# A change to a kernel

A Trainium2 kernel in Tile. Each change is traced through the code before it is run; then its result is given, and at the end why.

## The inputs

From the reference program:

~~~python
D_MODEL = 1024
BATCH = 1
SEQ = 512
DEPTH = 2
GRID_W = 64
CTX_LEN = 256
HEAD_DIM = 64
A_HEADS = 8
A_KV_HEADS = 2
A_WINDOW = 128
A_BLOCK = 128
B_HEADS = 8
NA_ROWS = 8
NA_COLS = 16
QA_W = A_HEADS * HEAD_DIM
KVA_W = A_KV_HEADS * HEAD_DIM
QKVB_W = B_HEADS * HEAD_DIM
EVEN_SPLITS = (QA_W, QA_W + KVA_W, QA_W + 2 * KVA_W, QA_W + 2 * KVA_W + QKVB_W, QA_W + 2 * KVA_W + 2 * QKVB_W)
EVEN_IN = QA_W + 2 * KVA_W + 3 * QKVB_W
EVEN_OUT = (A_HEADS + B_HEADS) * HEAD_DIM
C_HEADS = 16
C_Q_RANK = 384
C_KV_RANK = 256
C_NOPE = 64
C_ROPE = 32
C_V = 64
C_IN = C_Q_RANK + C_KV_RANK + C_ROPE
C_OUT = C_HEADS * C_V
Q_BLOCK = 128
D_FF = 4 * D_MODEL
N_EVEN = (DEPTH + 1) // 2
N_ODD = DEPTH // 2
ROPE_THETA = 10000.0
NORM_EPS = 1e-6
NEG_INF = -1e30
kernel_name = 'hybrid_prefix_dit_block'
~~~

The reference program's inputs, by name, type and shape:

~~~text
x: float32 [1, 512, 1024]
c: float32 [1, 1024]
ctx: float32 [1, 256, 1024]
c_ctx: float32 [1024]
ada_w: float32 [2, 1024, 6144]
ada_b: float32 [2, 6144]
norm_mix: float32 [2, 1024]
norm_mlp: float32 [2, 1024]
mlp_w1: float32 [2, 1024, 4096]
mlp_w2: float32 [2, 4096, 1024]
e_w_in: float32 [1, 1024, 2304]
e_w_out: float32 [1, 1024, 1024]
a_q_norm: float32 [1, 64]
a_k_norm: float32 [1, 64]
a_sink: float32 [1, 8]
b_q_norm: float32 [1, 64]
b_k_norm: float32 [1, 64]
b_rpb: float32 [1, 8, 15, 31]
o_w_in: float32 [1, 1024, 672]
o_qa_norm: float32 [1, 384]
o_kva_norm: float32 [1, 256]
o_w_uq: float32 [1, 384, 1536]
o_w_ukv: float32 [1, 256, 2048]
o_qn_nope: float32 [1, 64]
o_qn_rope: float32 [1, 32]
o_kn_nope: float32 [1, 64]
o_kn_rope: float32 [1, 32]
o_w_out: float32 [1, 1024, 1024]
~~~

## The kernel

This version passes the check below. Parts that the changes do not touch are left out, as marked.

~~~python
from collections import defaultdict
from contextlib import ExitStack
import numpy as np
import concourse.bass as bass
import concourse.tile as tile
from concourse import mybir
from concourse._compat import with_exitstack
F32 = mybir.dt.float32
F32R = mybir.dt.float32r
BF16 = mybir.dt.bfloat16
AF = mybir.ActivationFunctionType
ALU = mybir.AluOpType
# ... lines 13 to 15 left out
NT = NL + NCX
# ... lines 17 to 156 left out
class Side:
    def __init__(self, clock, g):
        self.clock, self.g = clock, g
        self.wants = next(g, None)
    def step(self, force=False):
        if self.wants is None:
            return False
        est = begins(self.clock, self.wants)
        if not force and (est is None or est > self.clock.t["pe"] + 0.1):
            return False
        self.wants = next(self.g, None)
        return True
    def finish(self):
        while self.step(True):
            pass
# ... lines 172 to 227 left out
):
    nc = tc.nc
    ctx.enter_context(tc.manual_schedule())
    ck = Clock()
    pe, act, dve, pool = (Engine(e, n, ck) for e, n in (
        (nc.tensor, "pe"), (nc.scalar, "act"), (nc.vector, "dve"), (nc.gpsimd, "pool")))
    sp = Engine(nc.sync, "sp", ck)
# ... lines 235 to 241 left out
    def area(tag):
        return big if tag in ("A", "B", "x") else late
    def ring(p, tag, n, shape, dtype=F32):
        return Ring(ck, p, [f"{tag}{i}" for i in range(n)], shape, dtype)
    def banks(*ids):
        return Ring(ck, pp, [f"b{i}" for i in ids], [128, 512])
# ... lines 248 to 254 left out
    sqs, qgs = lazy("sq", 2, [128, NT]), lazy("qg", 5, [128, NT])
# ... lines 256 to 291 left out
    class Weights:
# ... lines 293 to 307 left out
        def pump(self, force=False, eng=None):
            while self.loaded and self.his.ready() is not None and (
                    force or ck.done(self.loaded[0][0]) <= ck.t["pe"]):
# ... lines 311 to 330 left out
    def pick(n, psum):
        a = ck.t["act"] + 0.19 + n / 1200
        d = ck.t["dve"] + 0.07 + n / (960 if psum else 1920)
# ... lines 334 to 340 left out
    def pick2(n):
        d = ck.t["dve"] + 0.07 + n / 960
        p = ck.t["pool"] + 0.3 + 2.3 * n / 1000
# ... lines 344 to 438 left out
    def ada_stream(bank, mring, rows_, parts):
        steps = [(layer, j, e, k) for layer, j in parts for e in range(2) for k in range(8)]
        W.spare = 1
        yield [lambda: len(W.raws.free) > 0]
        nxt = ada_load(W.raws, *steps[0])
        ps = None
        for i, (layer, j, e, k) in enumerate(steps):
            raw = nxt
            yield [raw] + ([bank] if ps is None else [])
            if ps is None:
                ps = bank.get(f"ada_ps{layer}{j}")
            ada_mm(ps, e, k, raw)
            W.raws.put(raw)
            if i + 1 < len(steps):
                nxt = ada_load(W.raws, *steps[i + 1])
            if k == 7 and e == 1:
                yield [rows_]
                yield from ada_finish(ps, mring, rows_, layer, j)
                bank.put(ps)
                ps = None
        W.spare = 0
        W.load()
# ... lines 461 to 498 left out
    class Fold:
# ... lines 500 to 522 left out
        def stat(self):
# ... lines 524 to 531 left out
            self.r = qgs().get(f"fr_{self.name}")
# ... lines 533 to 539 left out
        def free(self):
            qgs().put(self.r)
# ... lines 542 to 614 left out
    def values(halves, M, O, P, PT, RB, sums):
        for hf in halves:
# ... lines 617 to 620 left out
            def pv(ci):
# ... lines 622 to 626 left out
                PT.put(pts.pop(ci))
            for ci in range(nch):
                kn, v, b0, nb, cs = hf.chunks[ci]
                w = nb * 128
                yield [M, PT] + hf.p
# ... lines 632 to 636 left out
                pts[ci] = PT.get(f"pt_{hf.name}{ci}")
# ... lines 638 to 669 left out
    def gemms(jobs, M):
        for job in jobs:
            yield [job.ready]
            yield from job.gemm(M)
            job.done = True
    def preps(jobs, M):
        for job in jobs:
# ... lines 677 to 679 left out
    def finishes(jobs, M):
        for job in jobs:
# ... lines 682 to 733 left out
    def square(dst, src):
        n = src.free_size()
        if ck.t["act"] + 0.19 + n / 1200 < ck.t["pool"] + 0.3 + 2.3 * n / 1000:
# ... lines 737 to 749 left out
    def mixer0(hh, hl, ap, oT):
        S, O, M, A = banks(0, 1, 2), banks(3), banks(4, 5, 6), banks(7)
        P = ring(ap, "P", 3, [128, 2, 648])
        PT = ring(ap, "PT", 3, [128, 512])
# ... lines 754 to 771 left out
        jobs, halves, named, finished = [], [], {}, []
# ... lines 773 to 936 left out
        jobs.append(kva)
        jobs += [Unit(u, [("q", 2, r_qa, None, 0)] * 2) for u in ("qa01", "qa23")]
# ... lines 939 to 982 left out
        def na_pair(i):
# ... lines 984 to 986 left out
            class KQ(Unit):
# ... lines 988 to 995 left out
                def prep(self, M):
                    if i == 0:
                        BT.free.append((ck.used(tab), "z1"))
                    yield [lambda: "toep" in box, BT]
                    box["b"] = BT.get(f"bt{i}")
                    for h in range(2):
                        bt = box["b"][:, h]
                        th = box["toep"][:, h * 480:h * 480 + 256].rearrange("p (r k j) -> p k r j", r=8, k=4)
                        for o0, k0, kn in ((0, 0, 4), (256, 1, 3), (448, 0, 3)):
                            v4 = lambda t: t[:, o0:o0 + kn * 64].rearrange("p (k r j) -> p k r j", k=kn, r=8)
                            pool.tensor_tensor(v4(bt), th[:, k0:k0 + kn], v4(nmask), op=ALU.add)
                    TO.put(box["toep"])
                    yield from super().prep(M)
            jobs.append(KQ(kn_, [("k", 3, None, g_kb, 8), ("q", 2, None, g_qb, 4)]))
            jobs.append(V(i, box))
            kk = lambda h: (named[kn_, 0][h], named[kn_, 0][2])
            q = lambda: named[kn_, 1]
            def cemit(blocks):
                def emit(h, c):
                    for b, n in enumerate(blocks):
                        qk(c[:, b, :], h, q(), n * 128, *kk(h), NL, NCX)
                return emit
            def local(f):
                def emit(h, s):
                    o, loc = 0, []
                    for b in range(2):
                        n = 2 * f + b
                        w = nkey[n]
                        qk(s[:, o:o + w], h, q(), n * 128, *kk(h), key0[n], w)
                        loc.append((s[:, o:o + w], b, w, box["b"][:, h, boff[n]:boff[n] + w]))
                        o += w
                    return loc
                return emit
            vs = lambda c, kn: LazyV(lambda h: box["v"][0:kn, c, 64 * h:64 * h + 64])
            ready = lambda: (kn_, 1) in named
            ctxc = [(128, vs(5 + c, 128), 0, 2, [c * 128] * 2) for c in range(2)]
            for f in range(2):
                ns = (2 * f, 2 * f + 1)
                chunks = list(ctxc)
                for c, (c0, kn) in enumerate(((0, 64), (64, 128), (192, 128), (320, 128), (448, 64))):
                    bl = [n for n in ns if key0[n] <= c0 and c0 + kn <= key0[n] + nkey[n]]
                    if bl:
                        chunks.append((kn, vs(c, kn), bl[0] - ns[0], len(bl), [256 + c0 - key0[n] for n in bl]))
                def dst(o, r, f=f):
                    d = oT[:, 4 + i, 0:NL].rearrange("p (r c j) -> p c r j", r=8, c=4)
                    v = lambda t: t.rearrange("p (c r j) -> p c r j", c=2, r=8)
                    dve.tensor_tensor(d[:, 2 * f:2 * f + 2], v(o), v(r), op=ALU.mult)
                def sdone(f=f):
                    if f == 1:
                        BT.put(box["b"])
                halves.append(Half(f"b{i}{f}", cemit(ns), [local(f)], chunks, dst, ready, sdone))
                halves[-1].vready = lambda: vn_ in named
            def dstc(o, r):
                dve.tensor_tensor(oT[:, 4 + i, NL:NT], o, r, op=ALU.mult)
            def sdonec():
                for ti in range(2):
                    for t in named[kn_, ti]:
                        QK.put(t)
            def vdonec():
                VF.put(box["v"])
                finished.append(4 + i)
            halves.append(Half(f"bc{i}", cemit((4, 5)), [], ctxc, dstc, ready, sdonec, vdonec))
            halves[-1].vready = lambda: vn_ in named
        for i in range(4):
            window_pair(i)
        for i in range(4):
            na_pair(i)
        wt = [W.take(f"kva_{j}") for j in range(2)]
        w = kva.weights(wt)
        six = banks(0, 1, 2, 3, 4, 5)
        ps = [six.get(f"g_kva{b}", [128, 256]) for b in range(6)]
        for k in range(8):
            for b in range(6):
                mm3t(ps[b], ha(k, b), w(k), k == 0, k == 7)
            if k == 3:
                W.release(wt[0])
        W.release(wt[1])
        for b in range(3):
            kva.evac(b, [ps[2 * b], ps[2 * b + 1]])
        dve.tensor_copy(wmask_b, wm)
        SQ.put(wm)
        kva.done = True
        turn = [0]
        weave(ck, [values(halves, M, O, P, PT, RB, SU), scores(halves, S, P, SU, 0, turn), scores(halves, S, P, SU, 1, turn), finishes(jobs, M), preps(jobs, M),
                   ada_stream(A, M, PT, [(0, 1), (0, 2)]), gemms(jobs[1:], M)])
    def mixer1(fold):
        S, O, M = banks(), banks(), banks(0, 1, 2, 3, 4, 5, 6, 7)
        def hand_over():
            yield [lambda: bool(lateP), M.need(4)]
            for r in (S, S, S, O):
                slot = min(M.free)
                M.free.remove(slot)
                r.free.append(slot)
        lr = big.tile([128, 2, 3072], F32R, tag="A", name="lr")
        kb = big.tile([128, 8, NT], F32R, tag="B", name="kb")
        zt = late.tile([128, 4096], F32, tag="oT1", name="zt")
        zq = zt[:, 0:1536].rearrange("p (k t) -> p k t", k=3)
        zkv = zt[:, 1536:3072].rearrange("p (k t) -> p k t", k=2)
        rope = zt[:, 3072:4096].rearrange("p (a t) -> p a t", a=2)
        act.dma_start(rope[64:96], rope96_in)
        tab = late.tile([128, 640], F32, tag="rope", name="ropeq")
        act.dma_start(tab, ropeq_in)
        qcos, qsin = tab[:, 0:128].rearrange("p (b d) -> p b d", b=4), tab[:, 128:].rearrange("p (x d) -> p x d", d=32)
        cq = tuple(lr[:, s, 0:1536].rearrange("p (k t) -> p k t", k=3) for s in range(2))
        ckv = tuple(lr[:, s, 1536:3072].rearrange("p (k t) -> p k t", k=2) for s in range(2))
        named, jobs, fins, halves, lateP = {}, [], [], [], {}
        sq_, qg_ = sqs(), qgs()
        R = slice(64, 96)
        a3 = (fold.hh, fold.hl)
        class Low(Wide):
            def __init__(self, name, k, nk, z, dst, gcol, rank, segs, sh):
                super().__init__(name, a3, segs)
                self.k, self.nk, self.z, self.dst, self.gcol, self.rank, self.sh = k, nk, z, dst, gcol, rank, sh
            def begin(self):
                yield [qg_]
                self.t, self.b = qg_.get(f"lt_{self.name}"), []
            def evac(self, ps, seg):
                fold.evac(ps, seg, self.t, self.b)
                z = self.z[:, self.k]
                for si, t0, n, o in seg[2]:
                    act.activation(z[:, t0:t0 + n], self.t[:, t0:t0 + n], AF.Identity, bias=self.b[0][:, si:si + 1])
            def finish(self, M):
                T = self.dst[0].shape[2]
                z = self.z[:, self.k]
                qg_.put(self.t)
                yield [sq_]
                sq = sq_.get(f"lsq_{self.name}")
                act.activation(sq[:, 0:T], z, AF.Square)
                if self.k == 0:
                    self.sh["acc"] = sq
                    return
                acc = self.sh["acc"]
                dve.tensor_tensor(acc[:, 0:T], acc[:, 0:T], sq[:, 0:T], op=ALU.add)
                sq_.put(sq)
                if self.k < self.nk - 1:
                    return
                yield [acc, M]
                st = M.get(f"lst_{self.name}", [128, 16])
                stats(st, acc, 0, 1, T // 128)
                sq_.put(acc)
                box = []
                yield from rsq([(st[:, 0:T // 128], 0, 1.0 / self.rank)], T // 128, self.name, box)
                M.put(st)
                for t0, n in SEG[:1 + (T == NT)]:
                    yield [box[0], M]
                    r = M.get(f"lr_{self.name}{t0}")
                    spread(r, box[0], t0, n)
                    for k in range(self.nk):
                        z = self.z[:, k, t0:t0 + n]
                        dve.scalar_tensor_tensor(z, z, gains_sb[:, self.gcol + k:self.gcol + k + 1], r[:, 0:n],
                                                 op0=ALU.mult, op1=ALU.mult)
                        split(self.dst[0][:, k, t0:t0 + n], self.dst[1][:, k, t0:t0 + n], z)
                    M.put(r)
                named[self.name] = True
        class Rot(Wide):
            def __init__(self):
                super().__init__("oi5", a3, fold.segs())
            def begin(self):
                yield [qg_]
                self.t, self.b = qg_.get("kr_t"), []
            def evac(self, ps, seg):
                fold.evac(ps, seg, self.t, self.b)
                for si, t0, n, o in seg[2]:
                    act.activation(self.t[R, t0:t0 + n], self.t[R, t0:t0 + n], AF.Identity,
                                   bias=self.b[0][R, si:si + 1])
            def gemm(self, M):
                yield from super().gemm(M)
                fold.free()
# ... lines 1164 to 1204 left out
        for k in range(2):
            jobs.append(Low(f"oi{3 + k}", k, 2, zkv, ckv, 10, 256, fold.segs(), {} if k == 0 else jobs[0].sh))
        lat_segs = [(256, 258, [(0, 256, 256, 0)], 256), (0, 256, [(0, 0, 256, 0)], None)]
        for k in range(3):
            jobs.append(Low(f"oi{k}", k, 3, zq, cq, 7, 384, lat_segs, {} if k == 0 else jobs[2].sh))
        fins += jobs
# ... lines 1211 to 1213 left out
        def mlapool():
# ... lines 1215 to 1219 left out
            lateP["PT"] = Slots([pc[:, 6 * NT + j * 512:6 * NT + (j + 1) * 512] for j in range(3)])
# ... lines 1221 to 1237 left out
        P, PT, Q = (SlotView(k) for k in ("P", "PT", "Q"))
# ... lines 1239 to 1377 left out
        for i in range(0, 8, 2):
# ... lines 1379 to 1381 left out
            jobs += trio
# ... lines 1383 to 1422 left out
        jobs[0].first(M, fold)
        weave(ck, [hand_over(), values(halves, M, O, P, PT, RB, SU), scores(halves, S, P, SU, 0, turn),
                   scores(halves, S, P, SU, 1, turn), finishes(fins, M), preps(jobs, M), gemms(jobs[1:], M)])
# ... lines 1426 to 1445 left out
    def mlp(M, layer, fold, xt, g, tags, side, nxt):
        T = fold.T
        segs = SEG[:1 + (T == NT)]
        def along():
            if side is not None:
                side.step()
        nf = None
        for c in range(4):
            uh = area(tags[0]).tile([128, 8, T], F32R, tag=tags[0], name=f"uh{layer}{c}")
            ul = area(tags[1]).tile([128, 8, T], F32R, tag=tags[1], name=f"ul{layer}{c}")
            for f in range(8):
# ... lines 1457 to 1474 left out
                r = qgs().get(f"r_{name}")
# ... lines 1476 to 1482 left out
                qgs().put(r)
# ... lines 1484 to 1488 left out
            for ms in ((0, 1), (2,), (3,), (4,), (5,), (6,), (7,)):
                wts = [W.take(f"w2_{layer}_{c}_{m}") for m in ms]
                if c == 3 and ms[0] == 0 and nxt is not None:
                    side.finish()
# ... lines 1493 to 1496 left out
                        for ps, (t0, n) in zip(pss[m], segs):
                            for k in ks:
                                mm3(ps[:, 0:n], tile8(wt)(k), cols((uh, ul), t0, n)(k), k == 0, k == 7)
                for wt in wts:
                    W.release(wt)
                for m in ms:
                    for si, (t0, n) in enumerate(segs):
                        add_res(xt, m, pss[m][si], g, t0, n, si)
                        M.put(pss[m][si])
                    if c == 3:
                        if nxt is None:
                            sp.dma_start(out[m * 128:(m + 1) * 128, :], xt[:, m, 0:NL])
                        else:
                            nf.put(m)
                    along()
        return nf
    hh = big.tile([128, 8, NT], F32R, tag="A", name="hh_a0")
    hl = big.tile([128, 8, NT], F32R, tag="B", name="hl_a0")
    allb = banks(0, 1, 2, 3, 4, 5, 6)
    with tc.tile_pool(name="az", bufs=1) as az:
        azr = Ring(ck, az, [f"az{i}" for i in range(16)], [128, 1024])
        azq = Ring(ck, az, [f"aq{i}" for i in range(3)], [128, NT])
        raws = [[ada_load(azr, 0, 0, e, k) for k in range(8)] for e in range(2)]
        W.load()
        silu()
        prepare_constants()
        acc = azq.get("nacc_a0")
        for k in range(8):
            sq = acc if k == 0 else azq.get(f"nsq_a0{k}")
            act.activation(sq, x_sb[:, k, :], AF.Square)
            if k:
                dve.tensor_tensor(acc, acc, sq, op=ALU.add)
                azq.put(sq)
        st = allb.get("nst_a0", [128, 16])
        stats(st, acc, 0, 1, 6)
        azq.put(acc)
        box = []
        run(rsq([(st[:, 0:6], 0, 1.0 / 1024)], 6, "a0", box))
        allb.put(st)
        rs = []
        for t0, n in SEG:
            r = allb.get(f"nr_a0{t0}")
            spread(r, box[0], t0, n)
            rs.append(r)
        for k in range(8):
            for r, (t0, n) in zip(rs, SEG):
                dve.tensor_tensor(x_sb[:, k, t0:t0 + n], x_sb[:, k, t0:t0 + n], r[:, 0:n], op=ALU.mult)
        for r in rs:
            allb.put(r)
        aps = allb.get("ada_ps00")
        for e in range(2):
            for k in range(8):
                ada_mm(aps, e, k, raws[e][k])
        run(ada_finish(aps, allb, azq, 0, 0))
        allb.put(aps)
        a, b = coefs(0, 0)
        for _ in range(2):
            W.pump(True, pool)
        for k in range(9):
            if k:
                dve.tensor_tensor(hl[:, k - 1, :], x_sb[:, k - 1, :], hh[:, k - 1, :].bitcast(F32), op=ALU.subtract)
            if k == 8:
                break
            for si, (t0, n) in enumerate(SEG):
                dve.tensor_scalar(x_sb[:, k, t0:t0 + n], x_sb[:, k, t0:t0 + n], a[:, k, si:si + 1], b[:, k, si:si + 1],
                                  op0=ALU.mult, op1=ALU.add)
            act.activation(hh[:, k, :], x_sb[:, k, :], AF.Copy)
    oT = big.tile([128, 8, NT], F32, tag="x", name="oT")
    ORDER = list(range(8))
    with tc.tile_pool(name="at0", bufs=1) as ap0:
        mixer0(hh, hl, ap0, oT)
    late = ctx.enter_context(tc.tile_pool(name="late", bufs=1))
    oh = big.tile([128, 8, NT], F32R, tag="A", name="oh0")
    ol = big.tile([128, 8, NT], F32R, tag="B", name="ol0")
    for k in ORDER:
        split(oh[:, k, :], ol[:, k, :], oT[:, k, :])
    x1 = big.tile([128, 8, NT], F32, tag="x", name="x1")
    for k in range(0, 8, 2):
        sp.dma_start(x1[:, k:k + 2, 0:NL], xv[:, k:k + 2])
        sp.dma_start(x1[:, k:k + 2, NL:NT], cv[:, k:k + 2])
# ... lines 1577 to 1583 stand in the diff
    oh1 = big.tile([128, 8, NL], F32R, tag="A", name="oh1")
    ol1 = late.tile([128, 8, NL], F32R, tag="C", name="ol1")
    for k in range(8):
        split(oh1[:, k, :], ol1[:, k, :], oT1[:, k, :])
    M = banks(0, 1, 2, 3, 4, 5, 6, 7)
    fold = Fold(M, x1, NL, coefs(1, 1), ("B", "D"), "m1")
    out_proj(M, (oh1, ol1), x1, gate(1, 0), SEG[:1], "oo", fold, list(range(8)))
    mlp(M, 1, fold, x1, gate(1, 1), ("A", "oT1"), None, None)
def _constants():
    f = np.float32
    ident = np.eye(128, dtype=f)
    perm = np.zeros((128, 32), f)
    for m in range(32):
        perm[64 + (m ^ 8), m] = 1
    t = np.arange(NL)
    row, col = t // 64, t % 64
    def table(dim):
        half = dim // 4
        inv = (f(10000.0) ** (-np.arange(half, dtype=f) / f(half))).astype(f)
        c, s = np.zeros((dim, NL), f), np.zeros((dim, NL), f)
        for p, pos in enumerate((row, col)):
            ang = pos.astype(f)[None, :] * inv[:, None]
            b = p * 2 * half
            c[b:b + half] = np.cos(ang)
            c[b + half:b + 2 * half] = np.cos(ang)
            s[b:b + half] = -np.sin(ang)
            s[b + half:b + 2 * half] = np.sin(ang)
        return np.stack([c, s], 1)
    def tokens(tab):
        return tab.reshape(tab.shape[0], 2, 4, 128).transpose(3, 1, 2, 0)
    t64, t32 = tokens(table(64)), tokens(table(32))
    rope = np.concatenate([t64[:, 0].reshape(128, 256), np.repeat(t64[:, 1][:, :, None], 4, 2).reshape(128, 1024)], 1)
    ropeq = np.concatenate([t32[:, 0].reshape(128, 128), np.repeat(t32[:, 1][:, :, None], 4, 2).reshape(128, 512)], 1)
    neg = f(-1e30)
    i, j = np.arange(128)[:, None], np.arange(128)[None, :]
    wmask = np.stack([np.where(j >= i, f(0), neg), np.where(j <= i, f(0), neg)], 1).astype(f)
    def nm(cb, k0, kn):
        m = np.zeros((8, 16, kn, 8, 8), f)
        for qi in range(16):
            c = 16 * cb + qi
            c0 = min(max(c - 8, 0), 48)
            for kg in range(kn):
                for kj in range(8):
                    kc = 8 * (k0 + kg) + kj
                    if not c0 <= kc < c0 + 16:
                        m[:, qi, kg, :, kj] = neg
        return m.reshape(128, kn * 64)
    nmask = np.concatenate([nm(1, 1, 4), nm(0, 0, 3), nm(3, 5, 3)], 1)
    return {"ident_in": ident, "perm_in": perm, "rope_in": rope, "ropeq_in": ropeq, "rope96_in": table(32),
            "wmask_in": wmask, "nmask_in": nmask}
def _tiles(w, c=128):
    k, n = w.shape
    return w.reshape(k // 128, 128, n // c, c).transpose(2, 1, 0, 3)
def _layout(i):
    def pad(v):
        return np.concatenate([v, np.zeros(128 - v.shape[0], v.dtype)])
    d = {}
    d["xT"] = i["x"][0].T
    d["ctxT"] = i["ctx"][0].T
    d["cc"] = np.stack([i["c"][0].reshape(8, 128).T, i["c_ctx"].reshape(8, 128).T], 2)
    d["ada_w"] = i["ada_w"]
    d["ada_b"] = i["ada_b"].reshape(2, 48, 128).transpose(2, 0, 1)
    d["norms"] = np.stack([i["norm_mix"].reshape(2, 8, 128), i["norm_mlp"].reshape(2, 8, 128)], 0).transpose(3, 0, 1, 2)
    d["mlp_w1"] = np.stack([_tiles(w) for w in i["mlp_w1"]])
    d["mlp_w2"] = np.stack([np.stack([_tiles(w[c * 1024:(c + 1) * 1024]) for c in range(4)]) for w in i["mlp_w2"]])
    t = _tiles(i["e_w_in"][0])
    units = [(4, 5), (0, 1), (2, 3)] + [(10 + j, 6 + j) for j in range(4)]
    d["e_w_in"] = np.stack([np.concatenate([t[a], t[b]], 2).reshape(128, 2, 4, 256).transpose(1, 0, 2, 3)
                            for a, b in units])
    d["e_w_v"] = t[14:18]
    d["e_w_out"] = _tiles(i["e_w_out"][0])
    two = lambda v: np.concatenate([v, v])
    kr = i["o_kn_rope"][0]
    cols = [two(i["a_q_norm"][0]), two(i["a_k_norm"][0]), two(i["b_q_norm"][0]), two(i["b_k_norm"][0]),
            two(i["o_kn_nope"][0]), pad(np.concatenate([i["o_qn_nope"][0], i["o_qn_rope"][0]])),
            np.concatenate([kr, kr, kr, kr])]
    cols += list(i["o_qa_norm"][0].reshape(3, 128)) + list(i["o_kva_norm"][0].reshape(2, 128))
    d["gains"] = np.stack(cols, 1)
    row = lambda v: np.broadcast_to(v.reshape(1, -1), (128, v.size))
    d["rows"] = np.concatenate([row(i["a_q_norm"]), row(i["a_k_norm"]), row(i["o_qn_rope"]), row(i["a_sink"])], 1)
# ... lines 1664 to 1692 left out
~~~

## The check

Each version is built for the chip and then run in the instruction-level simulator with its race detector on. The run must end, and the outputs must be finite and agree with the reference within bounds. A version can fail by a data race, a semaphore race, a deadlock, NaN or inf, wrong values, a read of memory that it has not written, or a refusal by the build. The simulator fills memory that was never written with NaN and refuses most reads of bytes that still belong to an earlier tile. Tile gives a tile its slot at its first write; tiles of one tag take their slots in the order in which the code first writes them, while other ready work may be reordered; a deadlock over slots is found when the kernel is built.

## Change 1, to the kernel above

~~~diff
--- before.py
+++ after.py
@@ -1577,7 +1577,7 @@
     M = banks(0, 1, 2, 3, 4, 5, 6)
     fold = Fold(M, x1, NT, coefs(0, 1), ("C", "D"), "m0")
     out_proj(M, (oh, ol), x1, gate(0, 0), SEG, "eo", fold, ORDER)
-    side = Side(ck, ada_stream(banks(7), M, qgs(), [(1, 0), (1, 1), (1, 2)]))
+    side = Side(ck, ada_stream(banks(7), M, qgs(), [(1, 0)]))
     fold = mlp(M, 0, fold, x1, gate(0, 1), ("A", "B"), side,
                lambda: Fold(M, x1, NT, coefs(1, 0), ("C", "D"), "a1"))
     oT1 = mixer1(fold)
~~~

### Trace

1. The diff has one hunk. It shortens the parts list handed to `ada_stream` for `side` from `[(1, 0), (1, 1), (1, 2)]` to `[(1, 0)]`. It touches the raw slots in `W.raws`, the bank from `banks(7)`, the rings `M` and `qgs()`, and whatever modulation values `ada_finish` stores for layer 1, parts 1 and 2. No shape, tag or operand is altered.

2. Trip count of the stream. `steps = [(layer, j, e, k) for layer, j in parts for e in range(2) for k in range(8)]` had 3·2·8 = 48 entries and now has 16. Trip 0 is (1,0,0,0): `ps` is None, so the bank is taken. Trip 8 is (1,0,1,0): the same `ps` accumulates the second half. Trip 15 is (1,0,1,7): the test `i + 1 < len(steps)` is 16 < 16, so no further load is made. `k == 7 and e == 1` holds, `ada_finish(ps, mring, rows_, 1, 0)` runs, and the bank is put back.

3. Does the shorter stream leak a slot or leave a bank held? Each raw is put back after `ada_mm`, no load is outstanding after trip 15, and `ps` is returned. Then `W.spare = 0` and `W.load()` run. Nothing remains held.

4. Can the earlier end starve `W`? `W.spare` returns to 0 sooner, which gives weights the raw slots earlier. The calls `W.take(...)` name their tiles themselves. The body of `W.load` is left out, but `W.load()` is the same closing call as before and now comes after 16 steps. At c == 3, `side.finish()` loops `while self.step(True)`, and `step` returns False once `wants` is None, so an exhausted generator is harmless. The calls of `along()` are guarded by the same test.

5. What did the removed parts supply? Initially `ada_finish(aps, allb, azq, 0, 0)` is followed by `coefs(0, 0)`. `mixer0` runs `ada_stream(A, M, PT, [(0, 1), (0, 2)])`, after which `gate(0, 0)`, `coefs(0, 1)` and `gate(0, 1)` are used. With `d["ada_b"]` reshaped to 48 column blocks per layer, and two 1024-wide halves per part, a part covers 16 blocks, so three parts cover the 48. Part 0 holds the first pair needed by `coefs(., 0)`; the remaining four vectors are in parts 1 and 2.

6. Who reads the layer 1 values? The lambda `Fold(M, x1, NT, coefs(1, 0), ("C", "D"), "a1")` needs part 0, still produced before `side.finish()` returns. After `mixer1`, the code reads `coefs(1, 1)`, then `out_proj(..., gate(1, 0), ...)`, then `mlp(M, 1, fold, x1, gate(1, 1), ...)`. Those need parts 1 and 2 of layer 1.

7. Is there another producer? The weave in `mixer1` lists `hand_over()`, `values`, two `scores`, `finishes`, `preps` and `gemms`; no `ada_stream` stands in it. The final `mlp` gets `side` None. The start-up loads `raws` are for (0, 0) only. The stream in `mixer0` covers only layer 0. Thus no printed line writes parts (1,1) and (1,2).

8. Could the reads fall on stale layer 0 values instead, giving finite wrong numbers? In the passing code, `gate(0, 1)` is passed into `mlp` before the stream runs, and `add_res(xt, m, pss[m][si], g, ...)` still uses it at c = 3, after `side.finish()` has completed all layer 1 parts. Unless it is a private copy, the layer 0 gate therefore lies apart from the layer 1 storage. The declaration of that storage and the bodies of `coefs` and `gate` are left out, so this is an inference from the lifetimes. It points to a per-layer region which the changed kernel never fills.

9. Effect of the missing writes. Layer 1's region for these parts holds fill, and `coefs(1, 1)` or `gate(1, 0)` is the first consumer. Semaphores cannot help: there is no write to wait on. The value would also enter `x1` through the gated residual and reach `out`.

10. Weighing: slots and banks close cleanly, and neither a race nor a cycle is seen. The certain fault is that the modulation of layer 1 is read for parts 1 and 2 with no producer on any schedule. The expected first report is a read of never-written memory; its fill showing as NaN is the near alternative, and stale finite values are less likely given step 8.

Verdict before the run: it reads memory that it has not written, or goes out of bounds (chance of passing: 2 in 100).

### Result

The version read memory that it had not written, or went out of bounds.

~~~text
RuntimeError: Attempt to read data for sbuf tensor mod1_105 (id: 22) accessed memory that's uninitialized
~~~

## Trying a fix

Steps 6 and 7 already found this fault: `mod1_105` is likely the layer 1 modulation tile, its parts 1 and 2 have no producer, yet `coefs(1, 1)`, `gate(1, 0)` and `gate(1, 1)` need them. The stream in `mixer0` can supply both while `side` keeps its short list.

~~~diff
--- before.py
+++ after.py
@@ -1078,5 +1078,5 @@
         turn = [0]
         weave(ck, [values(halves, M, O, P, PT, RB, SU), scores(halves, S, P, SU, 0, turn), scores(halves, S, P, SU, 1, turn), finishes(jobs, M), preps(jobs, M),
-                   ada_stream(A, M, PT, [(0, 1), (0, 2)]), gemms(jobs[1:], M)])
+                   ada_stream(A, M, PT, [(0, 1), (0, 2), (1, 1), (1, 2)]), gemms(jobs[1:], M)])
     def mixer1(fold):
         S, O, M = banks(), banks(), banks(0, 1, 2, 3, 4, 5, 6, 7)
~~~

The `mixer0` stream grows from 32 to 64 steps and `side` adds 16, so every part of layer 1 is written before its first reader. The longer stream keeps its own bank in `A` and one raw slot, puts each raw back before the next load, and adds no tile tag. The risks are left-out code: the layer 1 tile must likely exist before `mixer0`, and `W.spare` stays 1 for longer. The low id 22 points to an early allocation. Chance of passing: 86 in 100.

The patched version passed the check.

The run confirms that layer 1's parts 1 and 2 lacked a producer; the patched version was not run on a chip. The patch cures the fault and keeps the shortened `side`. It gives up nothing of the change, but moves those parts' 32 steps into `mixer0`, where `W.spare` stays 1 for longer. That `mod1_105` is layer 1's tile and allocated early were guesses at left-out lines. Splitting the parts otherwise between the two streams is another possible mend.

## Why change 1 failed

The rule that decides the case comes from the check: most reads, those of layer 1's parts 1 and 2 here among them, need an earlier write of the same bytes. Before the change, `side.finish()` at c == 3 completed all three parts of layer 1 before `mixer1` began.

A chip would be harmed too (not run): the code leaves needed values uncomputed, and the reads would take whatever SBUF held.

The trace in hindsight. The forecast was right, by the real cause. Steps 6 and 7 decided it, and they hold: they set the later readers against the list of streams and found no producer.

Step 8 rested on the left-out storage declaration and on the bodies of `coefs` and `gate`. The word "uninitialized" settles its doubt against stale layer 0 values. Step 4 rested in part on the left-out `W.load`. Step 5's assignment of vectors to parts was an inference. The exact first reader in step 9 stays likely, since the message names no instruction.

The patched version passed with the two parts finished in `mixer0`, before layer 0's last uses of `gate(0, 0)` and `gate(0, 1)`. That agrees with step 8's reading that the two layers' values lie apart.

To carry over. When a change shortens or moves entries in a work list that produces values, match every later read of those values, here each use of `coefs` and `gate`, to a producer that still finishes before it, whether a list entry or other code.
